# A change to a kernel

A Trainium2 kernel in raw Bass. Each change is traced through the code before it is run; then its result is given, and at the end why.

## The inputs

From the reference program:

~~~python
D_MODEL = 1024
BATCH = 1
SEQ = 256
DEPTH = 2
CTX_LEN = 256
GRID_W = 64
GLA_HEADS = 4
GLA_DK = 64
GLA_DV = 128
GLA_KW = GLA_HEADS * GLA_DK
GLA_VW = GLA_HEADS * GLA_DV
DECAY_RANK = 16
GATE_NORMALIZER = 16.0
CHUNK = 64
CONV_CH = D_MODEL - GLA_VW
CONV_K = 3
MIX_W = GLA_VW + CONV_CH
PROJ_SIZES = (GLA_KW, GLA_KW, GLA_VW, GLA_VW, DECAY_RANK, DECAY_RANK, CONV_CH, CONV_CH, CONV_CH)
PROJ_W = sum(PROJ_SIZES)
D_FF = 2816
N_EXPERTS = 8
TOP_K = 2
D_FF_EXPERT = 3584
N_DENSE = (DEPTH + 1) // 2
N_MOE = DEPTH // 2
EPS = 1e-6
kernel_name = "hybrid_gla_shortconv_moe_dit"
_drawn_inputs = setup_inputs
def setup_inputs(seed: int = 0) -> dict:
    key = jax.random.key(seed)
    ks = iter(jax.random.split(key, 32))
    nrm = lambda shape, scale: jax.random.normal(next(ks), shape, jnp.float32) * scale
    gain = lambda shape: 1.0 + nrm(shape, 0.02)
    d = D_MODEL
    return {
        "x": nrm((BATCH, SEQ, d), 1.0),
        "c": nrm((BATCH, d), 1.0),
        "ctx": nrm((BATCH, CTX_LEN, d), 1.0),
        "c_ctx": nrm((d,), 1.0),
        "w_mod": nrm((DEPTH, d, 6 * d), d ** -0.5),
        "b_mod": nrm((DEPTH, 6 * d), 0.02),
        "g_mix_pre": gain((DEPTH, d)),
        "g_mix_post": gain((DEPTH, d)),
        "w_in": nrm((DEPTH, d, PROJ_W), d ** -0.5),
        "w_decay": nrm((DEPTH, 2, DECAY_RANK, GLA_KW), DECAY_RANK ** -0.5),
        "b_decay": nrm((DEPTH, 2, GLA_KW), 0.5),
        "gla_norm": gain((DEPTH, GLA_DV)),
        "conv_w": nrm((DEPTH, CONV_K, CONV_CH), CONV_K ** -0.5),
        "w_out": nrm((DEPTH, MIX_W, d), MIX_W ** -0.5),
        "g_ffn_pre": gain((DEPTH, d)),
        "g_ffn_post": gain((DEPTH, d)),
        "w1": nrm((N_DENSE, d, D_FF), d ** -0.5),
        "w3": nrm((N_DENSE, d, D_FF), d ** -0.5),
        "w2": nrm((N_DENSE, D_FF, d), D_FF ** -0.5),
        "w_router": nrm((N_MOE, d, N_EXPERTS), d ** -0.5),
        "e_w1": nrm((N_MOE, N_EXPERTS, d, D_FF_EXPERT), d ** -0.5),
        "e_w3": nrm((N_MOE, N_EXPERTS, d, D_FF_EXPERT), d ** -0.5),
        "e_w2": nrm((N_MOE, N_EXPERTS, D_FF_EXPERT, d), D_FF_EXPERT ** -0.5),
    }
def setup_inputs(seed=0):
    import zlib
    import numpy as np
    out = dict(_drawn_inputs(seed))
    spreads = {}
    factors = {'gla_norm': 4.047}
    for name, (base, spread) in spreads.items():
        noise = np.random.default_rng([zlib.crc32(name.encode()), seed]).standard_normal(out[name].shape)
        drawn = base * np.exp(spread * noise) if base else spread * noise
        out[name] = __import__('jax').numpy.asarray(drawn.astype(out[name].dtype))
    for name, factor in factors.items():
        out[name] = (out[name] * factor).astype(out[name].dtype)
    return out
~~~

## The kernel

This version passes the check below. Parts that the changes do not touch are left out, as marked.

~~~python
from contextlib import ExitStack
import numpy as np
import concourse.bass as bass
from concourse import mybir
F32 = mybir.dt.float32
BF16 = mybir.dt.bfloat16
F32R = mybir.dt.float32r
I32 = mybir.dt.int32
U8 = mybir.dt.uint8
ALU = mybir.AluOpType
ACT = mybir.ActivationFunctionType
SILU = "silu_and_others"
LOG_AND_EXP = "natural_log_exp_and_others"
AX_X = mybir.AxisListType.X
P = 128
D = 1024
KD = D // P
CTX, SEQ = 256, 256
TOK = CTX + SEQ
TT = SEQ // P
DEPTH = 2
HEADS, DK, DV = 4, 64, 128
# ... lines 23 to 30 left out
JF = DFF // P
NE = 8
DFE = 3584
# ... lines 34 to 47 left out
RINGW = ROWS_AT + 1024
UNITS = 2 * JF
PAIRS = KD // 2
IN_UNITS = []
# ... lines 52 to 57 left out
BLK = 512
NB = DFE // BLK
PIECES = 6
PIECE = 4 * BLK
# ... lines 62 to 75 stand in the diff
STEPS = 2 * NB
# ... lines 77 to 88 stand in the diff
    eng.br_cond(chosen < FEW + 1, f"{tag}_few_in0", f"{tag}_wide_in0")
# ... lines 90 to 97 left out
        narrow_next = mid(e)
# ... lines 99 to 164 left out
    turn = [0]
# ... lines 166 to 190 left out
        blocks = range(4) if L == 0 else range(2, 4)
# ... lines 192 to 262 left out
def hybrid_backbone(nc, x, c, ctx_in, c_ctx, w_mod, b_mod, g_mix_pre, g_mix_post, w_in, w_decay, b_decay, gla_norm,
# ... lines 264 to 268 left out
    for n, (name, bank, chunks) in enumerate(uses):
# ... lines 270 to 281 left out
    for half in range(2):
# ... lines 283 to 293 left out
    with ExitStack() as stack:
        def sb(name, shape, dt=F32):
            return stack.enter_context(nc.sbuf_tensor(name, shape, dt))
        def sem(name):
            return stack.enter_context(nc.semaphore(name))
# ... lines 299 to 302 left out
        ring, ring_r = sb_twice("ring", [P, RINGW])
# ... lines 304 to 306 left out
        with nc.sbuf_tensor("below_rounded", [P, JF * TOK], F32):
            with nc.sbuf_tensor("work_rounded", [P, WORK - JF * TOK], F32R) as work_r:
# ... lines 309 to 312 left out
        ident = sb("ident", [P, P])
# ... lines 314 to 329 left out
        ps = [stack.enter_context(nc.psum_tensor(f"ps{i}", [P, 512], F32)) for i in range(8)]
# ... lines 331 to 362 left out
        xsel = part(2048, KD, P)
        xsel_high = part(0, KD, P, of=work_r)
        xsel_low = part(1024, KD, P, of=work_r)
        xsel2 = part(JF * TOK + 1024, KD, P)
# ... lines 367 to 374 left out
        esg = part(10240, 2, BLK)
        slotno = part(6144, 256)
        before = part(6400, P)
        tie = part(6528, NE * NE)
        rank_words = part(6592, 2, TT, NE * NE)
        last_place = WORK - PIECE
        spare_words = mixT[:, :, :].rearrange("p a b -> p (a b)")
# ... lines 382 to 389 stand in the diff
        highs = [x_low[:, 0:4, :].rearrange("p a b -> p (a b)"), x_low[:, 4:8, :].rearrange("p a b -> p (a b)"),
# ... lines 391 to 453 left out
        piece_in = [sem(f"piece_in{i}") for i in range(ESLOTS)]
        piece_free = [sem(f"piece_free{i}") for i in range(ESLOTS)]
        high_ready = sem("high_ready")
        high_used = sem("high_used")
        low_ready = sem("low_ready")
# ... lines 459 to 464 left out
        xsel_low_ready = sem("xsel_low_ready")
        swt_ready = sem("swt_ready")
        swt_done = sem("swt_done")
        extra_ready = sem("extra_ready")
        extra_done = sem("extra_done")
        gu_ready = sem("gu_ready")
        egate_ready = sem("egate_ready")
        esg_ready = sem("esg_ready")
        hid_ready = sem("hid_ready")
        turn_ready = sem("turn_ready")
        eh_ready = sem("eh_ready")
# ... lines 476 to 479 left out
        sum_done = sem("sum_done")
# ... lines 481 to 495 left out
        for name, tiles in sums:
# ... lines 497 to 556 left out
        def piece_words(e, key, of=ring):
            s = piece(e, key)[0]
            if s == ESLOTS - 2:
                return (rounded_words if of is ring_r else spare_words)[:, 0:PIECE]
# ... lines 561 to 566 stand in the diff
        free_count = [0] * ESLOTS
        freed_by = {}
        for e_ in range(NE):
# ... lines 570 to 578 stand in the diff
                else:
                    free_count[s_] += 1
                    freed_by[e_, key_] = (piece_free[s_], free_count[s_])
        def frees(ins, e, key):
            if freed_by[e, key][0] is piece_free[piece(e, key)[0]]:
                ins.then_inc(piece_free[piece(e, key)[0]], 1)
# ... lines 585 to 595 stand in the diff
            return w[0, expert, r0:r0 + tiles * P, a:a + n].rearrange("e (k p) n -> p (e k) n", p=P)
# ... lines 597 to 603 left out
        def _(sp):
# ... lines 605 to 644 left out
            for e in range(NE):
# ... lines 646 to 649 left out
                for key in ORDER:
                    s, turn_ = piece(e, key)
                    if turn_ == 0 and s < 2 * SLOTS:
                        sp.wait_ge(tile_ready, chunk_last[last_chunk[s // 2]] + 1)
                    elif turn_ == 0:
                        wait_tile(sp, ("mcol", 1, 11) if s == ESLOTS - 3 else ("y", 1, KD - 1))
                    else:
# ... lines 657 to 668 stand in the diff
                        sp.dma_start(dst, src).then_inc(piece_in[s], 16)
            for i in range(4):
                wait_drained(sp, ("out", i))
# ... lines 672 to 687 left out
        def _(pe):
# ... lines 689 to 1058 left out
            def last_gather(e):
                if e + 1 < NE:
# ... lines 1061 to 1141 stand in the diff
                add_slots(e, lambda s, half: yslot[H * half:H * half + H, 0:512],
                          lambda s, half: swt_up[H:2 * H, :] if half else swt[0:H, e % 2, :], 1)
                last_gather(e)
            def mid(e):
# ... lines 1146 to 1152 stand in the diff
                    for part_ in parts:
                        pe.wait_ge(high_ready, n + 1)
                        for q in part_:
                            cols = slice(q * BLK, (q + 1) * BLK)
                            pe.matmul(outs[q], high[q], w_high_[:, cols], start=q < first, stop=False,
                                      skip_group_check=True)
                            ins = pe.matmul(outs[q], low[q], w_high_[:, cols], start=False, stop=False,
                                            skip_group_check=True)
                        if part_ is parts[-1]:
                            ins.then_inc(high_used, 1)
# ... lines 1163 to 1196 stand in the diff
                    pe.wait_ge(eh_ready, e * STEPS + 2 * b + 2)
                    pe.wait_ge(eh_low_ready, e * STEPS + 2 * b + 2)
                    for i in range(2):
                        js = [2 * i + q // 2 for q in range(4)]
                        ins = piece_product(("dn", b, i), [ps[q % 2][:] for q in range(4)],
                                            [eh_high[:, b % 2, j * P:(j + 1) * P] for j in js],
                                            [eh_low[:, b % 2, j * P:(j + 1) * P] for j in js],
                                            2 if b == 0 and i == 0 else 0, 2 if b == NB - 1 and i == 1 else 0,
                                            ((0, 2), (1, 3)) if b == NB - 1 and i == 1 else (range(4),))
                    return ins
# ... lines 1207 to 1232 stand in the diff
                add_slots(e, lambda s, half: yslot[:, half * 512:(half + 1) * 512],
                          lambda s, half: swt[:, e % 2, :], 1, FAR_SUMS)
                if e == NE - 1:
                    pe.wait_ge(sum_done, 4 * NE)
            def big(e):
# ... lines 1238 to 1250 left out
                pe.wait_ge(swt_done, e + 1)
                for t in range(TT):
# ... lines 1253 to 1262 stand in the diff
                                key = ("dn", b, i)
                                wait_piece(pe, e, key)
                                for jj in range(2):
                                    j = 2 * i + jj
                                    for half in range(2):
                                        o = jj * D + half * BLK
                                        ins = pe.matmul(ps[half][:], big_eh[:, 2 * t + b % 2, j * P:(j + 1) * P],
                                                        piece_words(e, key)[:, o:o + BLK],
                                                        start=(j == 0), stop=(j == 3), skip_group_check=True)
# ... lines 1272 to 1310 stand in the diff
                pe.wait_ge(y_vector, STEPS * (e + 1))
# ... lines 1312 to 1330 left out
        def _(act):
# ... lines 1332 to 1484 left out
                wait_tile(act, ("P", L, len(LEVELS), 3))
# ... lines 1486 to 1553 left out
                wait_tile(act, ("gate", i))
# ... lines 1555 to 1562 left out
            def take_gather(e, to):
                act.wait_ge(gather_ready, 2 * e + 2)
                act.copy(to[:, 4:8, :], ps[5][:].rearrange("p (m t) -> p m t", m=4)).then_inc(xsel_scalar, 1)
            def few(e):
# ... lines 1567 to 1583 stand in the diff
            def mid(e):
                narrow_next = act.mark_branch_hint_location()
                def split(n):
                    if n < PER:
                        at_ = e * PER + n
                        wait_piece(act, e, ORDER[n])
# ... lines 1590 to 1601 stand in the diff
                    act.wait_ge(turn_ready, e * STEPS + 2 * b + 2)
                    act.copy(eh_high[:, b % 2, :], ps[6 + b % 2][:]).then_inc(eh_ready, 2)
                for n in range(PER + 2):
                    if n == 2:
# ... lines 1606 to 1634 stand in the diff
            def rest():
                for n, (t, half) in enumerate(SUMS):
                    i = 2 * t + half
                    act.wait_ge(sum_done, 4 * (NE - 1) + n + 1)
# ... lines 1639 to 1647 left out
        def _(dve):
# ... lines 1649 to 1684 left out
            def low_part(dst, src, high):
                return dve.tensor_tensor(dst, src, high, ALU.subtract)
# ... lines 1687 to 1878 left out
                        wait_tile(dve, ("P", L, s - 1, 3))
# ... lines 1880 to 1942 left out
                wait_tile(dve, ("P", L, len(LEVELS) - 1, 3))
# ... lines 1944 to 2117 left out
            def select(e):
                if e >= 2:
                    dve.wait_ge(sum_done, 4 * (e - 1))
                for t in range(TT):
                    one_hot = (small[:, 2:4, :] if e else place)[:, t, e:e + 1]
                    part_of = (small[:, 4:6, :] if e else share)[:, t, e:e + 1]
                    dve.tensor_scalar(selg[:, e % 2, t, :], slotno, one_hot, None,
                                      ALU.is_equal).then_inc(sel_ready, 1)
                    dve.tensor_scalar(selw[:, e % 2, t, :], slotno, one_hot, part_of,
                                      ALU.is_equal, ALU.mult).then_inc(sel_ready, 1)
            def arrange():
                R = NE - 1
# ... lines 2130 to 2182 left out
            def few(e):
                H = FEW
                dve.sem_inc(extra_done, 3)
                dve.sem_inc(low_ready, PER)
                dve.sem_inc(eh_low_ready, STEPS)
# ... lines 2188 to 2202 stand in the diff
                    take_weights(e + 1)
            def few_end(e):
                H = FEW
# ... lines 2206 to 2208 left out
            def mid(e):
                narrow_next = dve.mark_branch_hint_location()
                dve.sem_inc(extra_done, 3)
                def split(n):
# ... lines 2213 to 2227 stand in the diff
                             eh_high[:, b % 2, :].bitcast(F32)).then_inc(eh_low_ready, 2)
                for n in range(PER + 2):
                    if n == 2:
                        dve.wait_ge(xsel_scalar, e + 1)
                        low_part(xsel_low[:, 4:8, :], ps[5][:].rearrange("p (m t) -> p m t", m=4),
# ... lines 2233 to 2246 stand in the diff
                dve.wait_ge(y_ready, STEPS * (e + 1))
                dve.tensor_copy(yslot[:, 512:1024], ps[1][:]).then_inc(y_vector, STEPS)
                add_slots(e, FAR_SUMS)
                return narrow_next
            def big(e):
# ... lines 2252 to 2254 left out
                for half in range(2):
                    dve.wait_ge(extra_ready, 3 * e + half + 1)
                    dve.tensor_copy(xsel2[:, 4 * half:4 * half + 4, :],
# ... lines 2258 to 2265 stand in the diff
                                dve.wait_ge(y_vector, e * STEPS + 2 * (b - 1) + t + 1)
                            for half in range(2):
                                y = (yslot2 if t else yslot)[:, half * 512:(half + 1) * 512]
                                if b == 0:
                                    ins = dve.tensor_copy(y, ps[half][:])
                                else:
                                    ins = dve.tensor_tensor(y, y, ps[half][:], ALU.add)
# ... lines 2273 to 2292 stand in the diff
                add_slots(e)
# ... lines 2294 to 2336 left out
~~~

## The check

Each version is built for the chip and then run in the instruction-level simulator with its race detector on. The run must end, and the outputs must be finite and agree with the reference within bounds. A version can fail by a data race, a semaphore race, a deadlock, NaN or inf, wrong values, a read of memory that it has not written, or a refusal by the build. The simulator fills memory that was never written with NaN and refuses most reads of bytes that still belong to an earlier tile. The race detector takes semaphore waits and drains, with what follows from them, as order. Queue order serves between TensorE's matmuls and transposes, except in the row-tile case below; on another engine it does not order a compute instruction's write after an earlier compute instruction's read, whatever the distance. It also counts as data races, when nothing orders them, two engines on one PSUM bank and 32-partition quadrant, reads included; two matmuls from different row tiles of one tiling mode into one bank and quadrant; and two Pool instructions in which different Q7 cores both read or both write the same 16 partitions, the cores being counted from each operand's start partition. A wait on an engine's compute instruction covers its earlier compute instructions. Most reads of SBUF or PSUM bytes last written under another tensor's name are refused, padding included.

## Change 1, to the kernel above

~~~diff
--- before.py
+++ after.py
@@ -62,14 +62,17 @@
 ESLOTS = RINGW // PIECE + 2
 WORK = 15360
 FEW = 64
-SPANS = [[b for b in (2 * s, 2 * s + 1) if b < NB] for s in range((NB + 1) // 2)]
+SPANS = [[0, 1, 2, 3], [4, 5, 6]]
 NS = len(SPANS)
-ROUNDS = [2 * KD // (4 // len(blocks)) for blocks in SPANS]
 def gate_up(s):
-    return [("gu", s, i) for i in range(ROUNDS[s])]
-def downs(s):
-    return [("dn", b, i) for b in SPANS[s] for i in range(2)]
-ORDER = sum([gate_up(s) + (downs(s - 1) if s else []) for s in range(NS)], []) + downs(NS - 1)
+    return [(w, s, k) for w in "gu" for k in range(KD)]
+def gates(s):
+    return gate_up(s)[:KD]
+def ups(s):
+    return gate_up(s)[KD:]
+def downs(*blocks):
+    return [("dn", b, i) for b in blocks for i in range(2)]
+ORDER = gates(0) + ups(0) + gates(1) + downs(0, 1) + ups(1) + downs(2, 3, 4, 5, 6)
 PLACE = {piece: n for n, piece in enumerate(ORDER)}
 PER = len(ORDER)
 HIGHS = 3
@@ -77,12 +80,12 @@
 SUMS = [(t, half) for half in range(2) for t in range(2)]
 NEAR_SUMS, FAR_SUMS = (2, 3, 6, 7), (0, 1, 6, 7)
 def big_step(b, t):
-    blocks = SPANS[b // 2]
-    return 4 * (b // 2) + t * len(blocks) + b % 2
-gates_end = [("gu", s, ROUNDS[s] - 2) for s in range(NS)]
-ups_end = [("gu", s, ROUNDS[s] - 1) for s in range(NS)]
-turns_at = {("gu", s, ROUNDS[s] // 2 - 1): SPANS[s - 1] for s in range(1, NS)}
-turns_at["dn", NB - 3, 1] = SPANS[NS - 1]
+    s = 0 if b in SPANS[0] else 1
+    return 2 * SPANS[s][0] + t * len(SPANS[s]) + b - SPANS[s][0]
+gates_at = {("g", 0, KD - 1): (0, 1), ("u", 0, 0): (2, 3), ("g", 1, KD - 1): (4, 5), ("u", 1, KD // 2): (6,)}
+hidden_at = {("u", 0, KD - 1): (0, 1), ("g", 1, 0): (2, 3), ("u", 1, KD - 1): (4, 5), ("dn", 2, 0): (6,)}
+turns_at = {("g", 1, KD // 2 - 1): (0, 1), ("u", 1, KD // 2 - 1): (2, 3), ("dn", 2, 1): (4,), ("dn", 3, 1): (5,),
+            ("dn", 4, 1): (6,)}
 def lay_out(nc, eng, tag, count_of, few_head, few, few_end, mid, mid_end, big, rest):
     root = nc.cur_bb
     chosen = count_of(eng, 0)
@@ -382,8 +385,13 @@
         hid = sq
         eh = spare_words[:, PIECE:PIECE + 2 * BLK].rearrange("p (a n) -> p a n", a=2)
         big_words = hT[:, :, :].rearrange("p a b -> p (a b)")
-        big_hid = big_words[:, 0:4 * BLK].rearrange("p (a n) -> p a n", a=4)
-        big_eh = big_words[:, 4 * BLK:8 * BLK].rearrange("p (a n) -> p a n", a=4)
+        big_eh = spare_words[:, PIECE:PIECE + 4 * BLK].rearrange("p (a n) -> p a n", a=4)
+        def hidden_words(b):
+            return esg[:, b % 4, :] if b % 4 < 2 else hid[:, b % 4 - 2, :]
+        def big_hidden(b, t):
+            if b == NB - 1:
+                return esg[:, t, :]
+            return big_words[:, (4 * t + b % 4) * BLK:(4 * t + b % 4 + 1) * BLK]
         rounded_words = x_high[:, :, :].rearrange("p a b -> p (a b)")
         eh_high = rounded_words[:, PIECE:PIECE + 2 * BLK].rearrange("p (a n) -> p a n", a=2)
         eh_low = rounded_words[:, PIECE + 2 * BLK:PIECE + 4 * BLK].rearrange("p (a n) -> p a n", a=2)
@@ -561,6 +569,8 @@
             if s == ESLOTS - 1:
                 return work_r[:, last_place - JF * TOK:] if of is ring_r else work[:, last_place:]
             return of[:, s * PIECE:(s + 1) * PIECE]
+        def piece_width(key):
+            return PIECE if key[0] == "dn" else BLK * len(SPANS[key[1]])
         def wait_piece(eng, e, key):
             s, turn_ = piece(e, key)
             eng.wait_ge(piece_in[s], 16 * (turn_ + 1))
@@ -570,9 +580,9 @@
             for key_ in ORDER:
                 s_ = piece(e_, key_)[0]
                 kind_, n_, i_ = key_
-                if kind_ == "gu" and i_ == ROUNDS[n_] - 2:
+                if kind_ == "g" and i_ == KD - 1:
                     freed_by[e_, key_] = (egate_ready, e_ * STEPS + 2 * SPANS[n_][-1] + 2)
-                elif kind_ == "gu" and i_ == ROUNDS[n_] - 1:
+                elif kind_ == "u" and i_ == KD - 1:
                     freed_by[e_, key_] = (gu_ready, e_ * STEPS + 2 * SPANS[n_][-1] + 2)
                 elif key_ == ("dn", NB - 1, 1):
                     freed_by[e_, key_] = (y_ready, STEPS * (e_ + 1))
@@ -585,11 +595,11 @@
         def wait_free(eng, at_):
             eng.wait_ge(*freed_by[at_ // PER, ORDER[at_ % PER]])
         def gate_bank(b):
-            return ps[2 + b % 2]
+            return ps[(2, 3, 6, 7, 2, 3, 4)[b]]
         def up_bank(b):
-            return ps[3] if len(SPANS[b // 2]) == 1 else ps[6 + b] if b < 2 else ps[4 + b % 2]
-        def narrow_bank(b):
-            return ps[(4 if b // 2 == 1 else 2) + b % 2]
+            return ps[(4, 5, 0, 1, 5, 2, 3)[b]]
+        def narrow_bank(w, b):
+            return ps[(2 if w == "g" else 4) + b // 2 % 2]
         def rows(w, a, n):
             return w[:, a:a + n].rearrange("(k p) n -> p k n", p=P)
         def expert_rows(w, expert, r0, tiles, a, n):
@@ -657,12 +667,11 @@
                         wait_free(sp, e * PER + PLACE[key] - ESLOTS)
                     dst = piece_words(e, key)
                     kind, n, i = key
-                    if kind == "gu":
-                        tiles = 4 // len(SPANS[n])
-                        width = PIECE // tiles
-                        w = e_w3 if i % 2 else e_w1
-                        src = expert_rows(w, expert, (i // 2) * tiles * P, tiles, 2 * BLK * n, width)
-                        sp.dma_start(dst.rearrange("p (k n) -> p k n", k=tiles), src).then_inc(piece_in[s], 16)
+                    if kind in "gu":
+                        width = BLK * len(SPANS[n])
+                        w = e_w3 if kind == "u" else e_w1
+                        src = expert_rows(w, expert, i * P, 1, BLK * SPANS[n][0], width)
+                        sp.dma_start(dst[:, 0:width].rearrange("p (k n) -> p k n", k=1), src).then_inc(piece_in[s], 16)
                     else:
                         r0 = n * BLK + i * 2 * P
                         src = e_w2[0, expert, r0:r0 + 2 * P, :].rearrange("e (p k) n -> p (e k n)", k=2)
@@ -1061,81 +1070,88 @@
                     gather(e + 1, 1)
             def every_second(a, j):
                 return a.rearrange("p (i c q) -> p i q c", i=2, q=2)[:, j // 2, j % 2]
-            def few_hidden(e, s, part_):
+            def few_hidden(e, w, s, part_):
                 H = FEW
-                blocks = SPANS[s]
-                tiles = 4 // len(blocks)
-                if part_ == 0 and s >= 2:
-                    pe.wait_ge(hid_ready, e * STEPS + 2 * (SPANS[2][0] if s == 3 else SPANS[0][-1]) + 2)
-                half = ROUNDS[s] // 2
-                for i in range(part_ * half, (part_ + 1) * half, 2):
-                    pair = [("gu", s, i + w) for w in range(2)]
-                    for key in pair:
-                        wait_piece(pe, e, key)
-                    for kk in range(tiles):
-                        k = (i // 2) * tiles + kk
-                        for n, b in enumerate(blocks):
-                            at_ = (kk * len(blocks) + n) * BLK
-                            for w in range(2):
-                                ins = pe.matmul(narrow_bank(b)[H * w:H * w + H, :], xsel[:, k, 0:H],
-                                                piece_words(e, pair[w])[:, at_:at_ + BLK],
-                                                start=(k == 0), stop=(k == KD - 1), skip_group_check=True)
-                                if kk == tiles - 1 and b == blocks[-1]:
-                                    frees(ins, e, pair[w])
-                                    if k == KD - 1:
-                                        ins.then_inc(gu_ready if w else egate_ready, 2 * len(blocks))
+                for k in range(part_ * (KD // 2), (part_ + 1) * (KD // 2)):
+                    key = (w, s, k)
+                    wait_piece(pe, e, key)
+                    words = piece_words(e, key)
+                    for b in SPANS[s][::2]:
+                        n = BLK if b + 1 in SPANS[s] else BLK // 2
+                        for side in range(2):
+                            o = (b - SPANS[s][0]) * BLK + side * n
+                            ins = pe.matmul(narrow_bank(w, b)[H * side:H * side + H, 0:n], xsel[:, k, 0:H],
+                                            words[:, o:o + n], start=(k == 0), stop=(k == KD - 1),
+                                            skip_group_check=True)
+                    frees(ins, e, key)
+                    if k == KD - 1:
+                        ins.then_inc(gu_ready if w == "u" else egate_ready, 2 * len(SPANS[s]))
             def few_head(e, settled):
                 pe.wait_ge(xsel_vector, e + 1)
                 if e and settled:
                     pe.wait_ge(sum_done, 4 * e)
-                few_hidden(e, 0, 0)
+                few_hidden(e, "g", 0, 0)
             def few(e):
                 H = FEW
                 pe.sem_inc(extra_ready, 3)
                 pe.sem_inc(high_used, PER)
                 def turn(b):
-                    pe.wait_ge(hid_ready, e * STEPS + 2 * b + 2)
-                    if b >= 2:
-                        pe.wait_ge(eh_ready, e * STEPS + 2 * (b - 2) + 2)
-                    for q in range(2):
-                        ins = pe.transpose(ps[6 + b % 2][:, q * P:(q + 1) * P],
-                                           hid[:, b % 2, 0:2 * P].rearrange("p (c q) -> p q c", q=2)[:, q], ident[:])
-                    ins.then_inc(turn_ready, 2)
-                def down(b, parts=(0, 1)):
-                    pe.wait_ge(eh_ready, e * STEPS + 2 * b + 2)
-                    for i in parts:
+                    acc = ps[6 + b // 2 % 2]
+                    if b == NB - 1:
+                        pe.wait_ge(hid_ready, e * STEPS + 2 * b + 2)
+                        for q in range(2):
+                            ins = pe.transpose(acc[:, q * P:(q + 1) * P],
+                                               hid[:, 1, 0:2 * P].rearrange("p (c q) -> p q c", q=2)[:, q], ident[:])
+                        ins.then_inc(turn_ready, 2)
+                    else:
+                        pe.wait_ge(hid_ready, e * STEPS + 2 * b + 4)
+                        if b >= 4:
+                            pe.wait_ge(eh_ready, e * STEPS + 2 * b - 4)
+                        for j in range(4):
+                            ins = pe.transpose(acc[:, j * P:(j + 1) * P], every_second(hid[:, b // 2 % 2, :], j),
+                                               ident[:])
+                        ins.then_inc(turn_ready, 4)
+                def down(b):
+                    pe.wait_ge(eh_ready, e * STEPS + (2 * b + 2 if b == NB - 1 else 4 * (b // 2) + 4))
+                    for i in range(2):
                         key = ("dn", b, i)
                         wait_piece(pe, e, key)
                         for jj in range(2):
                             j = 2 * i + jj
+                            at_ = (jj * 2 + i) * H if b == NB - 1 else j * P + b % 2 * H
                             for half in range(2):
                                 o = jj * D + half * BLK
-                                ins = pe.matmul(ps[0][H * half:H * half + H, :],
-                                                eh[:, b % 2, ((j % 2) * 2 + j // 2) * H:][:, 0:H],
+                                ins = pe.matmul(ps[0][H * half:H * half + H, :], eh[:, b // 2 % 2, at_:at_ + H],
                                                 piece_words(e, key)[:, o:o + BLK],
                                                 start=(b == 0 and j == 0), stop=(b == NB - 1 and j == 3),
                                                 skip_group_check=True)
                         frees(ins, e, key)
                     return ins
                 pe.wait_ge(xsel_scalar, e + 1)
-                few_hidden(e, 0, 1)
-                for s in range(1, NS):
-                    few_hidden(e, s, 0)
-                    if e and s == 1:
-                        pe.wait_ge(sum_done, 4 * e)
-                    for b in SPANS[s - 1]:
-                        turn(b)
-                    few_hidden(e, s, 1)
-                    if s < NS - 1:
-                        for b in SPANS[s - 1]:
-                            down(b)
+                few_hidden(e, "g", 0, 1)
+                few_hidden(e, "u", 0, 0)
+                few_hidden(e, "u", 0, 1)
+                pe.wait_ge(esg_ready, e * STEPS + 2 * len(SPANS[0]))
+                few_hidden(e, "g", 1, 0)
+                if e:
+                    pe.wait_ge(sum_done, 4 * e)
+                turn(0)
+                turn(2)
+                few_hidden(e, "g", 1, 1)
+                down(0)
+                down(1)
+                pe.wait_ge(hid_ready, e * STEPS + 2 * len(SPANS[0]))
+                few_hidden(e, "u", 1, 0)
+                few_hidden(e, "u", 1, 1)
+                down(2)
+                turn(4)
                 next_gather(e)
-                down(NB - 3)
-                down(NB - 2, (0,))
+                down(3)
+                turn(NB - 1)
+                down(4)
                 if e + 1 < NE:
                     turn_weights(e + 1)
-                turn(NB - 1)
-                down(NB - 2, (1,))
+                down(5)
                 down(NB - 1).then_inc(y_ready, STEPS)
             def few_end(e):
                 H = FEW
@@ -1146,7 +1162,8 @@
                 if e:
                     narrow_next = pe.mark_branch_hint_location()
                 pe.sem_inc(extra_ready, 3)
-                def piece_product(key, outs, high, low, first, last, parts=(range(4),)):
+                def piece_product(key, outs, high, low, first, last, parts=None):
+                    parts = parts or (range(len(outs)),)
                     n = e * PER + PLACE[key]
                     w_high_ = highs[n % HIGHS]
                     w_low_ = piece_words(e, key, ring_r)
@@ -1163,34 +1180,26 @@
                         pe.wait_ge(low_ready, n + 1)
                         for q in part_:
                             ins = pe.matmul(outs[q], high[q], w_low_[:, q * BLK:(q + 1) * BLK], start=False,
-                                            stop=q >= 4 - last, skip_group_check=True)
+                                            stop=q >= len(outs) - last, skip_group_check=True)
                         if len(parts) > 1:
                             ins.then_inc(y_ready, STEPS // 2)
                     frees(ins, e, key)
                     return ins
-                def hidden(s, part_):
+                def hidden(w, s, part_):
                     blocks = SPANS[s]
                     nb = len(blocks)
-                    tiles = 4 // nb
-                    half = ROUNDS[s] // 2
-                    for i in range(part_ * half, (part_ + 1) * half):
-                        if i == 0 and s:
-                            pe.wait_ge(esg_ready, e * STEPS + 2 * SPANS[s - 1][-1] + 2)
-                        if i == 1 and s >= 2:
-                            pe.wait_ge(hid_ready, e * STEPS + 2 * SPANS[s - 1][-1] + 2)
-                        bank_of_ = up_bank if i % 2 else gate_bank
-                        ks = [(i // 2) * tiles + q // nb for q in range(4)]
-                        ins = piece_product(("gu", s, i), [bank_of_(blocks[q % nb])[:] for q in range(4)],
-                                            [xsel_high[:, k, :] for k in ks], [xsel_low[:, k, :] for k in ks],
-                                            nb if i < 2 else 0, nb if i >= ROUNDS[s] - 2 else 0)
-                        if i >= ROUNDS[s] - 2:
-                            ins.then_inc(gu_ready if i % 2 else egate_ready, 2 * nb)
+                    outs = [(up_bank if w == "u" else gate_bank)(b)[:] for b in blocks]
+                    for k in range(part_ * (KD // 2), (part_ + 1) * (KD // 2)):
+                        ins = piece_product((w, s, k), outs, [xsel_high[:, k, :]] * nb, [xsel_low[:, k, :]] * nb,
+                                            nb if k == 0 else 0, nb if k == KD - 1 else 0)
+                    if part_:
+                        ins.then_inc(gu_ready if w == "u" else egate_ready, 2 * nb)
                 def turn(b):
                     pe.wait_ge(hid_ready, e * STEPS + 2 * b + 2)
                     if b >= 2:
                         pe.wait_ge(eh_low_ready, e * STEPS + 2 * (b - 2) + 2)
                     for j in range(4):
-                        ins = pe.transpose(ps[6 + b % 2][:, j * P:(j + 1) * P], every_second(hid[:, b % 2, :], j),
+                        ins = pe.transpose(ps[6 + b % 2][:, j * P:(j + 1) * P], every_second(hidden_words(b), j),
                                            ident[:])
                     ins.then_inc(turn_ready, 2)
                 def down(b):
@@ -1207,26 +1216,39 @@
                 pe.wait_ge(xsel_vector, e + 1)
                 if e:
                     pe.wait_ge(sum_done, 4 * e)
-                for s in range(NS):
-                    hidden(s, 0)
-                    if s:
-                        for b in SPANS[s - 1]:
-                            turn(b)
-                    else:
-                        pe.wait_ge(xsel_low_ready, e + 1)
-                    hidden(s, 1)
-                    if e == 0 and s == 0:
-                        narrow_next = pe.mark_branch_hint_location()
-                    if s and s < NS - 1:
-                        for b in SPANS[s - 1]:
-                            down(b)
+                hidden("g", 0, 0)
+                pe.wait_ge(xsel_low_ready, e + 1)
+                hidden("g", 0, 1)
+                if e == 0:
+                    narrow_next = pe.mark_branch_hint_location()
+                hidden("u", 0, 0)
+                hidden("u", 0, 1)
+                pe.wait_ge(esg_ready, e * STEPS + 2 * len(SPANS[0]))
+                pe.wait_ge(hid_ready, e * STEPS + 2)
+                hidden("g", 1, 0)
+                turn(0)
+                turn(1)
+                hidden("g", 1, 1)
+                pe.wait_ge(hid_ready, e * STEPS + 2 * len(SPANS[0]))
+                down(0)
+                down(1)
+                pe.wait_ge(esg_ready, e * STEPS + 2 * (NB - 1))
+                hidden("u", 1, 0)
+                turn(2)
+                turn(3)
+                hidden("u", 1, 1)
+                down(2)
+                turn(4)
+                pe.wait_ge(esg_ready, e * STEPS + STEPS)
                 next_gather(e)
-                down(NB - 3)
-                turn(NB - 1)
-                down(NB - 2)
+                down(3)
+                turn(5)
+                down(4)
+                turn(6)
+                down(5)
                 if e + 1 < NE:
                     turn_weights(e + 1)
-                down(NB - 1)
+                down(6)
                 last_gather(e)
                 return narrow_next
             def mid_end(e):
@@ -1253,10 +1275,10 @@
                     ins = pe.transpose(ps[7][:, t * P:(t + 1) * P], selw[:, e % 2, t, P:2 * P], ident[:])
                 ins.then_inc(extra_ready, 1)
                 pe.wait_ge(extra_done, 3 * (e + 1))
-                def down(s):
-                    for b in SPANS[s]:
+                def down(*blocks):
+                    for b in blocks:
                         for t in range(2):
-                            pe.wait_ge(eh_ready, e * STEPS + big_step(b, t) + 1)
+                            pe.wait_ge(eh_ready, e * STEPS + 2 * b + t + 1)
                             if b or t:
                                 pe.wait_ge(y_vector, e * STEPS + 2 * b + t)
                             for i in range(2):
@@ -1272,39 +1294,51 @@
                                 if t == 1 and i == 0:
                                     frees(ins, e, key)
                             ins.then_inc(y_ready, 1)
-                def turn(s):
-                    for t in range(2):
-                        for b in SPANS[s]:
+                def turn(*blocks):
+                    for b in blocks:
+                        for t in range(2):
                             pe.wait_ge(hid_ready, e * STEPS + big_step(b, t) + 1)
-                            pe.wait_ge(eh_ready, e * STEPS + big_step(b, t))
+                            if b or t:
+                                pe.wait_ge(eh_ready, e * STEPS + 2 * b + t)
                             for j in range(4):
-                                ins = pe.transpose(ps[6 + b % 2][:, j * P:(j + 1) * P],
-                                                   every_second(big_hid[:, 2 * t + b % 2, :], j), ident[:])
+                                ins = pe.transpose(ps[6 + t][:, j * P:(j + 1) * P], every_second(big_hidden(b, t), j),
+                                                   ident[:])
                             ins.then_inc(turn_ready, 1)
-                for s in range(NS):
+                def hidden(w, s, t):
                     nb = len(SPANS[s])
-                    tiles = 4 // nb
-                    for t in range(2):
-                        x = xsel2 if t else xsel
-                        if s or t:
-                            pe.wait_ge(hid_ready, e * STEPS + big_step(SPANS[s][0], t))
-                        for i in range(ROUNDS[s]):
-                            key = ("gu", s, i)
-                            wait_piece(pe, e, key)
-                            for q in range(4):
-                                k = (i // 2) * tiles + q // nb
-                                acc = ps[2 + 2 * (i % 2) + q % nb]
-                                ins = pe.matmul(acc[:], x[:, k, :], piece_words(e, key)[:, q * BLK:(q + 1) * BLK],
-                                                start=(k == 0), stop=(k == KD - 1))
-                            if t == 1:
-                                frees(ins, e, key)
-                            if t == 1 and i == ROUNDS[s] - 2:
-                                ins.then_inc(egate_ready, 2 * nb)
-                        ins.then_inc(gu_ready, nb)
+                    for k in range(KD):
+                        key = (w, s, k)
+                        wait_piece(pe, e, key)
+                        for q in range(nb):
+                            ins = pe.matmul(ps[2 + q][:], (xsel2 if t else xsel)[:, k, :],
+                                            piece_words(e, key)[:, q * BLK:(q + 1) * BLK],
+                                            start=(k == 0), stop=(k == KD - 1))
+                        if t == 1:
+                            frees(ins, e, key)
+                    ins.then_inc(gu_ready if w == "u" else egate_ready, nb)
+                def gate_and_up(s, between=lambda: None):
+                    first, nb = e * STEPS + 2 * SPANS[s][0], len(SPANS[s])
                     if s:
-                        down(s - 1)
-                    turn(s)
-                down(NS - 1)
+                        pe.wait_ge(hid_ready, first)
+                    hidden("g", s, 0)
+                    pe.wait_ge(esg_ready, first + nb)
+                    hidden("g", s, 1)
+                    pe.wait_ge(esg_ready, first + 2 * nb)
+                    between()
+                    hidden("u", s, 0)
+                    pe.wait_ge(hid_ready, first + nb)
+                    hidden("u", s, 1)
+                def first_downs():
+                    down(0, 1)
+                    turn(2, 3)
+                gate_and_up(0)
+                turn(0, 1)
+                gate_and_up(1, first_downs)
+                down(2, 3)
+                turn(4, 5)
+                down(4, 5)
+                turn(6)
+                down(6)
                 next_gather(e)
                 if e + 1 < NE:
                     turn_weights(e + 1)
@@ -1567,17 +1601,29 @@
                 H = FEW
                 act.sem_inc(high_ready, PER)
                 take_gather(e, xsel)
-                for blocks in SPANS:
-                    for b in blocks:
-                        act.wait_ge(gu_ready, e * STEPS + 2 * b + 2)
-                        if b >= 2:
-                            act.wait_ge(hid_ready, e * STEPS + 2 * (b - 2) + 2)
-                        act.activation(esg[H:2 * H, b % 2, :], narrow_bank(b)[0:H, :], ACT.Silu).then_inc(esg_ready, 2)
-                    if e == NE - 1 and blocks is SPANS[-1]:
-                        act.preload_act_table_set(LOG_AND_EXP)
-                    for b in blocks:
-                        act.wait_ge(turn_ready, e * STEPS + 2 * b + 2)
-                        act.copy(eh[:, b % 2, 0:256], ps[6 + b % 2][:, 0:256]).then_inc(eh_ready, 2)
+                def gate(b):
+                    n = BLK // 2 if b == NB - 1 else BLK
+                    blocks = 1 if b == NB - 1 else 2
+                    act.wait_ge(egate_ready, e * STEPS + 2 * (b + blocks))
+                    if b >= 4:
+                        act.wait_ge(hid_ready, e * STEPS + 2 * (b - 2))
+                    act.activation(esg[:, b // 2 % 2, 0:n], narrow_bank("g", b)[:, 0:n],
+                                   ACT.Silu).then_inc(esg_ready, 2 * blocks)
+                def turned(b):
+                    n = BLK // 2 if b == NB - 1 else BLK
+                    blocks = 1 if b == NB - 1 else 2
+                    act.wait_ge(turn_ready, e * STEPS + 2 * (b + blocks))
+                    act.copy(eh[:, b // 2 % 2, 0:n], ps[6 + b // 2 % 2][:, 0:n]).then_inc(eh_ready, 2 * blocks)
+                gate(0)
+                gate(2)
+                turned(0)
+                turned(2)
+                gate(4)
+                gate(NB - 1)
+                if e == NE - 1:
+                    act.preload_act_table_set(LOG_AND_EXP)
+                turned(4)
+                turned(NB - 1)
             def few_end(e):
                 act.wait_ge(y_ready, STEPS * (e + 1))
                 act.copy(yslot[0:FEW, 0:512], ps[0][0:FEW, :]).then_inc(y_scalar, STEPS)
@@ -1590,12 +1636,13 @@
                         if at_ >= HIGHS:
                             act.wait_ge(high_used, at_ - HIGHS + 1)
                             act.wait_ge(low_ready, at_ - HIGHS + 1)
-                        act.copy(highs[at_ % HIGHS], piece_words(e, ORDER[n])).then_inc(high_ready, 1)
+                        cols = slice(0, piece_width(ORDER[n]))
+                        act.copy(highs[at_ % HIGHS][:, cols], piece_words(e, ORDER[n])[:, cols]).then_inc(high_ready, 1)
                 def gate(b):
                     act.wait_ge(egate_ready, e * STEPS + 2 * b + 2)
-                    if b >= 2:
-                        act.wait_ge(hid_ready, e * STEPS + 2 * (b - 2) + 2)
-                    act.activation(esg[:, b % 2, :], gate_bank(b)[:], ACT.Silu).then_inc(esg_ready, 2)
+                    if b >= 4:
+                        act.wait_ge(turn_ready, e * STEPS + 2 * (b - 4) + 2)
+                    act.activation(hidden_words(b), gate_bank(b)[:], ACT.Silu).then_inc(esg_ready, 2)
                     if e == NE - 1 and b == NB - 1:
                         act.preload_act_table_set(LOG_AND_EXP)
                 def turned(b):
@@ -1606,29 +1653,32 @@
                         take_gather(e, xsel_high)
                     split(n)
                     used = ORDER[n - 2] if n >= 2 else None
-                    if used in gates_end:
-                        for b in SPANS[used[1]]:
-                            gate(b)
-                    if used in turns_at:
-                        for b in turns_at[used]:
-                            turned(b)
+                    for b in gates_at.get(used, ()):
+                        gate(b)
+                    for b in turns_at.get(used, ()):
+                        turned(b)
                 act.wait_ge(y_ready, STEPS * e + STEPS // 2)
                 act.copy(yslot[:, 0:512], ps[0][:]).then_inc(y_scalar, STEPS)
                 return narrow_next
             def big(e):
                 act.sem_inc(high_ready, PER)
                 take_gather(e, xsel)
-                for blocks in SPANS:
+                def gate(s):
                     for t in range(2):
-                        for b in blocks:
-                            act.wait_ge(gu_ready, e * STEPS + big_step(blocks[-1], t) + 1)
-                            if big_step(b, t) >= 2:
-                                act.wait_ge(hid_ready, e * STEPS + big_step(b, t) - 1)
-                            act.activation(esg[:, b % 2, :], ps[2 + b % 2][:], ACT.Silu).then_inc(esg_ready, 1)
-                    for t in range(2):
-                        for b in blocks:
-                            act.wait_ge(turn_ready, e * STEPS + big_step(b, t) + 1)
-                            act.copy(big_eh[:, 2 * t + b % 2, :], ps[6 + b % 2][:]).then_inc(eh_ready, 1)
+                        act.wait_ge(egate_ready, e * STEPS + 2 * SPANS[s][0] + (t + 1) * len(SPANS[s]))
+                        for q, b in enumerate(SPANS[s]):
+                            if b in (4, 5):
+                                act.wait_ge(turn_ready, e * STEPS + 2 * (b - 4) + t + 1)
+                            act.activation(big_hidden(b, t), ps[2 + q][:], ACT.Silu).then_inc(esg_ready, 1)
+                def turned(*blocks):
+                    for b in blocks:
+                        for t in range(2):
+                            act.wait_ge(turn_ready, e * STEPS + 2 * b + t + 1)
+                            act.copy(big_eh[:, 2 * t + b % 2, :], ps[6 + t][:]).then_inc(eh_ready, 1)
+                gate(0)
+                turned(0, 1)
+                gate(1)
+                turned(2, 3, 4, 5, 6)
                 act.sem_inc(y_scalar, STEPS)
                 if e == NE - 1:
                     act.preload_act_table_set(LOG_AND_EXP)
@@ -2188,15 +2238,17 @@
                 dve.sem_inc(xsel_low_ready, 1)
                 dve.wait_ge(swt_done, e + 1)
                 dve.tensor_copy(swt_up[H:2 * H, :], swt[0:H, e % 2, :])
-                for b in range(NB):
-                    dve.wait_ge(esg_ready, e * STEPS + 2 * b + 2)
-                    if b >= 2:
-                        dve.wait_ge(turn_ready, e * STEPS + 2 * (b - 2) + 2)
-                    for q in range(2):
-                        cols = slice(q * 256, (q + 1) * 256)
-                        dve.tensor_tensor(hid[H * q:H * q + H, b % 2, 0:256], esg[H:2 * H, b % 2, cols],
-                                          narrow_bank(b)[H:2 * H, cols], ALU.mult).then_inc(hid_ready, 1)
-                    if b == 1 and e + 1 < NE:
+                for b in (0, 2, 4, NB - 1):
+                    n = BLK // 2 if b == NB - 1 else BLK
+                    blocks = 1 if b == NB - 1 else 2
+                    dve.wait_ge(esg_ready, e * STEPS + 2 * (b + blocks))
+                    dve.wait_ge(gu_ready, e * STEPS + 2 * (b + blocks))
+                    if b >= 4:
+                        dve.wait_ge(turn_ready, e * STEPS + 2 * (b - 2))
+                    x = b // 2 % 2
+                    dve.tensor_tensor(hid[:, x, 0:n], esg[:, x, 0:n], narrow_bank("u", b)[:, 0:n],
+                                      ALU.mult).then_inc(hid_ready, 2 * blocks)
+                    if b == 2 and e + 1 < NE:
                         select(e + 1)
                 if e + 1 < NE:
                     take_gather(e + 1)
@@ -2213,15 +2265,13 @@
                     if n < PER:
                         at_ = e * PER + n
                         dve.wait_ge(high_ready, at_ + 1)
-                        low_part(piece_words(e, ORDER[n], ring_r), piece_words(e, ORDER[n]),
-                                 highs[at_ % HIGHS].bitcast(F32)).then_inc(low_ready, 1)
+                        cols = slice(0, piece_width(ORDER[n]))
+                        low_part(piece_words(e, ORDER[n], ring_r)[:, cols], piece_words(e, ORDER[n])[:, cols],
+                                 highs[at_ % HIGHS][:, cols].bitcast(F32)).then_inc(low_ready, 1)
                 def gate(b):
                     dve.wait_ge(esg_ready, e * STEPS + 2 * b + 2)
                     dve.wait_ge(gu_ready, e * STEPS + 2 * b + 2)
-                    if b >= 2:
-                        dve.wait_ge(turn_ready, e * STEPS + 2 * (b - 2) + 2)
-                    dve.tensor_tensor(hid[:, b % 2, :], esg[:, b % 2, :], up_bank(b)[:],
-                                      ALU.mult).then_inc(hid_ready, 2)
+                    dve.tensor_tensor(hidden_words(b), hidden_words(b), up_bank(b)[:], ALU.mult).then_inc(hid_ready, 2)
                 def turned(b):
                     dve.wait_ge(eh_ready, e * STEPS + 2 * b + 2)
                     low_part(eh_low[:, b % 2, :], ps[6 + b % 2][:],
@@ -2233,14 +2283,12 @@
                                  xsel_high[:, 4:8, :].bitcast(F32)).then_inc(xsel_low_ready, 1)
                     split(n)
                     used = ORDER[n - 2] if n >= 2 else None
-                    if used in ups_end:
-                        for b in SPANS[used[1]]:
-                            gate(b)
-                    if used == ("gu", 1, 5) and e + 1 < NE:
+                    for b in hidden_at.get(used, ()):
+                        gate(b)
+                    if used == ("g", 1, 5) and e + 1 < NE:
                         select(e + 1)
-                    if used in turns_at:
-                        for b in turns_at[used]:
-                            turned(b)
+                    for b in turns_at.get(used, ()):
+                        turned(b)
                 if e + 1 < NE:
                     take_gather(e + 1)
                     take_weights(e + 1)
@@ -2258,8 +2306,8 @@
                                     ps[4 + half][:].rearrange("p (m t) -> p m t", m=4)).then_inc(extra_done, 1)
                 dve.wait_ge(extra_ready, 3 * e + 3)
                 dve.tensor_copy(swt2, ps[7][:, 0:SEQ]).then_inc(extra_done, 1)
-                def add(s):
-                    for b in SPANS[s]:
+                def add(*blocks):
+                    for b in blocks:
                         for t in range(2):
                             dve.wait_ge(y_ready, e * STEPS + 2 * b + t + 1)
                             if b:
@@ -2273,20 +2321,19 @@
                             ins.then_inc(y_vector, 1)
                         if b < NB - 1:
                             dve.sem_inc(piece_free[piece(e, ("dn", b, 1))[0]], 1)
-                for s, blocks in enumerate(SPANS):
+                def gate(s):
                     for t in range(2):
-                        for b in blocks:
+                        dve.wait_ge(gu_ready, e * STEPS + 2 * SPANS[s][0] + (t + 1) * len(SPANS[s]))
+                        for q, b in enumerate(SPANS[s]):
                             dve.wait_ge(esg_ready, e * STEPS + big_step(b, t) + 1)
-                            if s:
-                                dve.wait_ge(turn_ready, e * STEPS + big_step(b - 2, t) + 1)
-                            up = ps[4 + b % 2]
-                            dve.tensor_tensor(big_hid[:, 2 * t + b % 2, :], esg[:, b % 2, :], up[:],
-                                              ALU.mult).then_inc(hid_ready, 1)
-                    if s:
-                        add(s - 1)
-                    if s == 1 and e + 1 < NE:
-                        select(e + 1)
-                add(NS - 1)
+                            h = big_hidden(b, t)
+                            dve.tensor_tensor(h, h, ps[2 + q][:], ALU.mult).then_inc(hid_ready, 1)
+                gate(0)
+                add(0, 1)
+                gate(1)
+                if e + 1 < NE:
+                    select(e + 1)
+                add(2, 3, 4, 5, 6)
                 if e + 1 < NE:
                     take_gather(e + 1)
                     take_weights(e + 1)
~~~

### Trace

1. Hunks, in order.
- Constants: SPANS becomes [[0,1,2,3],[4,5,6]]; ORDER is g0, u0, g1, dn 0-1, u1, dn 2-6. PER goes from 42 to 8·4+14 = 46. STEPS stays 14.
- `big_step` and the tables `gates_at`, `hidden_at`, `turns_at`.
- Buffers: `big_eh` moves to `spare_words`; `hidden_words` and `big_hidden` cover esg, hid and hT.
- `piece_width`; `freed_by` keyed on "g" and "u"; new bank tables; SP loads.
- PE: `few_hidden`, `few`, `piece_product`, mid `hidden`, the mid order, and the big loops.
- ACT and DVE: few, mid and big loops to match.

2. Pieces. Span 0 rows are 2048 wide, span 1 rows 1536. SP writes `dst[:, 0:width]`; mid copies and subtracts only `cols`; `piece_product` walks 4 or 3 outputs. The unwritten 512 columns of a span 1 piece are never read. Index ranges are g0 0-7, u0 8-15, g1 16-23, dn0-1 24-27, u1 28-35, dn2-6 36-45. Closed by the `cols` slices.

3. Frees. ("g",0,7) waits egate_ready e·14+8. Mid and few give +8 then +6; big gives 4, 8, 11, 14. ("u",1,7) waits gu_ready 14, and all three paths reach it. Closed by the `nb` increments.

4. Mid banks. Gates use 2,3,6,7,2,3,4; ups use 4,5,0,1,5,2,3. Before g1 PE waits esg_ready 8 and hid_ready 2: banks 2 and 3 have been read by ACT, bank 4 by DVE. turn(0) and turn(1) on 6 and 7 follow esg_ready 8. down(0) on 0 and 1 follows hid_ready 8. u1 on 5, 2, 3 follows esg_ready 12. next_gather follows esg_ready 14, which covers gate block 6 in ps4. Within the expert this closes.

5. Does mid deadlock? At n=17 DVE runs hidden blocks 0 and 1, needing split(17); ACT's split(17) needs high_used 15 of this expert, and PE finishes u0 without hid_ready. At n=25 ACT runs gates 4 and 5 after g1; split(25) needs 23 pieces used. At n=34 gate(6) waits turn_ready 6, and turn(2) follows u1 k=3. turned(4), (5), (6) follow dn2, dn3, dn4, as PE's turns do. No cycle is found.

6. Big. Gate and up share ps2-5; each half waits for the reads of the one before (esg first+4, first+8, hid first+4). Blocks 4 and 5 overwrite hT slots after turn_ready 2(b−4)+t+1. Block 6 goes to esg. turn(2) follows down(0,1) on PE, so `big_eh` is reused only after its readers, given that ACT waits on turn_ready. DVE's add(0,1) precedes gate(1), and PE runs `first_downs` before u1. Closed.

7. Few, narrow banks. g uses ps2 (blocks 0-1), ps3 (2-3), ps2 (4-5), ps3 (6); u uses ps4, 5, 4, 5. hid_ready goes 4, 8, 12, 14; esg_ready and eh_ready likewise. g1 waits esg_ready 8; u1 waits hid_ready 8; gate(4) waits hid_ready 4, gate(6) waits 8. u0 writes ps4 and ps5 after xsel_vector and xsel_scalar. All closed. DVE's multiply takes one SBUF and one PSUM tensor from partition 0, which is legal.

8. Few, turn banks: `acc = ps[6 + b // 2 % 2]`. turn(0) uses ps6, turn(2) ps7, turn(4) ps6, and turn(6) gives 6//2%2 = 1, so ps7. The removed code put turn(6) at `ps[6 + b % 2]`, so ps6. turn(4) waits eh_ready 4. turn(6) has no eh_ready wait, but down(2) and down(3) waited 4·1+4 = 8, so ps7 is free of turned(2). Closed for the turns among themselves.

9. What else uses ps7 near there? New few tail: down(3), turn(6) to ps7, down(4), `turn_weights(e + 1)`, down(5), down(6). `turned(NB - 1)` on ACT copies `ps[7][:, 0:256]`, then adds 2 to reach eh_ready 14. PE waits eh_ready 14 only in down(6); down(4) and down(5) wait 4·2+4 = 12. So from turn(6) to down(6) ps7 belongs to an unfinished ACT read.

10. Which bank does turn_weights write? Its body is left out. Printed evidence: in big, `pe.wait_ge(swt_done, e + 1)` stands directly before the transposes of selw into `ps[7]`. That wait makes sense if DVE's take_weights reads swt out of ps7. Old few called turn_weights right after `down(NB - 2, (0,))`, whose wait on block 5's eh_ready released ps7, with turn(6) going to ps6. Old and new mid both call it after block 5's down, while turn(6) may still sit in ps6, so ps6 is excluded. Old few had block 6's gate and up pending in ps2, so ps2 is excluded too. ps3 and ps5 are not strictly excluded. ps7 fits every printed placement.

11. With ps7, the transposes of turn_weights(e+1) write the bank that ACT's turned(6) reads. Could something order them? turn_weights needs selw, hence sel_ready from select(e+1), which DVE runs at b == 2, long before. Neither the wait on hid_ready 14 in turn(6) nor eh_ready 12 covers the copy. PE order puts turn(6) before the weights but says nothing of ACT's read. The Trainium skill's PSUM page says that two engines on one bank and quadrant collide even at disjoint columns, a read against a TensorE write included, so column layout is no help.

12. Is few reached? It takes experts with at most 64 slots; 256 tokens with TOP_K 2 over 8 experts average 64 each, so some experts very likely take it, and `e + 1 < NE` holds for all but the last.

13. Related place: mid's g0 now opens ps7 (gate block 3) at the head of an expert. For e > 0 the wait `sum_done, 4 * e` follows DVE's take_weights in DVE order. For e = 0, of DVE's counts only xsel_vector is waited; where DVE takes swt(0) is left out, so this remains a second possible collision on the same bank.

14. Ranking. The firmest finding is few: turn(6) moved to ps7 and turn_weights is issued before eh_ready 14. It rests on an inference about one unseen bank, strongly indicated by the swt_done wait. Counts, widths, frees and waits elsewhere close. The forecast is a PSUM data race between PE's weight transposes and ACT's copy of block 6 from ps7.

Verdict before the run: it fails with a data race (chance of passing: 30 in 100).

### Result

The version failed with a data race.

~~~text
PsumBankConflict: PSUM bank conflict (core 0): PE WRITE(ps7) and the earlier DVE READ(ps7) both use PSUM bank 7, partitions 0-31, and nothing orders them: the earlier instruction is DVE instruction #1005 and engine PE is only synchronized with DVE instructions through #1004.
Prior Instruction I-25881 : DVE TensorCopy wait:S[swt_ready]>=1 out=[dt.float32@work_set+7168:[[15360, 128], [1, 256]]] in=[dt.float32@ps7_set:[[512, 128], [1, 256]]]  update:S[swt_done]++1
Current Instruction I-6626 :  PE Matmult out=[dt.float32@ps7_set:[[512, 128], [1, 512]]] in=[dt.float32r@hT_rounded_set+1536:[[4096, 128], [1, 512]], dt.float32r@work_rounded_set:[[4096, 128], [1, 128]]] start_tensor_calc=True stop_tensor_calc=False tile_size=(128, 128) tile_position=(0, 0) 
~~~

## Trying a fix

Step 13's collision: PE's first piece writes gate block 3 into `ps7` after DVE #1004, while #1005 copies expert 0's weights out. A wait on `swt_done` orders it. The copy also confirms steps 9-11's bank, so few needs `eh_ready` 14 before `turn_weights(e + 1)`.

~~~diff
--- before.py
+++ after.py
@@ -1151,4 +1151,5 @@
                 down(4)
                 if e + 1 < NE:
+                    pe.wait_ge(eh_ready, (e + 1) * STEPS)
                     turn_weights(e + 1)
                 down(5)
@@ -1217,4 +1218,5 @@
                 if e:
                     pe.wait_ge(sum_done, 4 * e)
+                pe.wait_ge(swt_done, e + 1)
                 hidden("g", 0, 0)
                 pe.wait_ge(xsel_low_ready, e + 1)
~~~

The weights' copy of expert e raises `swt_done` to e + 1 and, by DVE order, needs nothing from mid's first product, so the first wait ends. In few, `turn(NB - 1)` comes before the new wait, and ACT's `turned(NB - 1)` then brings `eh_ready` to 14 within the expert. Neither closes a cycle on printed lines. The remaining risk is another fault later in the change that this early stop hid. Chance of passing: 72 in 100.

The patched version passed the check.

The run ended and passed with both waits together. It was not run on a chip, and neither wait was tested alone. The mid wait cures the reported collision and gives up PE's chance to start the first product before the copy ends. The few wait rests on `turn_weights`, whose body is left out. It brings forward a count that `down(6)` waits for anyway. The forecast's "needs nothing from mid's first product" guesses, for expert 0, at left-out lines. All of the regrouping stays.

## Why change 1 failed

The earlier kernel wrote this bank early as well, as `up_bank(1)`, but in piece 1. By then piece 0 had waited `low_ready`, raised by DVE's split, which likely follows the copy in DVE order; the check lets a wait on an engine's compute instruction cover its earlier compute instructions.

By the Trainium skill's PSUM page, a TensorE write and a VectorE read in one bank and quadrant at the same time raise PSUM_COLLISION and can spoil the data. A chip is exposed wherever the two overlap.

The trace in hindsight. The outcome was foretold, but from a leading cause other than the reported one. Step 13 held the reported one and left it open, because the lines that take swt(0) are not printed. Step 14 ranked the few path first, with PE's transposes against ACT's copy; the run names another pair. Its "waits elsewhere close" is false, since no wait ahead of mid's g0 covers that copy for expert 0. Step 6's counts hold for span 0 only: with `nb` at 3, span 1 waits for `first + 3` and `first + 6`, and the ordering it concludes still holds.

Step 10 inferred the bank of `turn_weights`, and the reported copy supports it. The few fault of steps 8 to 11 is thus likely real, but no run reported it. The patched version adds a wait there too, and its pass does not show that the wait was needed.

To carry over. When a regrouping moves the first write of a PSUM bank earlier, list the last accesses by other engines to that bank and quadrant, first trip included, and check that a wait ahead of that write orders them, directly or by what follows from it. A wait that comes after the write, as `low_ready` does in piece 0, is too late.
